# A change to a kernel

A Trainium2 kernel in Tile for eight cores. Each change is traced through the code before it is run; then its result is given, and at the end why.

## The inputs

From the reference program:

~~~python
D_MODEL = 2048
BATCH = 1
SEQ = 512
DEPTH = 1
GRID_W = 64
CTX_LEN = 256
EPS = 1e-6
N_MOD = 6
M_HEADS = 4
M_HEAD_DIM = 256
M_WIDTH = M_HEADS * M_HEAD_DIM
M_CHUNK = 64
M_GATES = 4 * M_HEADS
M_COLS = 4 * M_WIDTH + M_GATES
CV_WIDTH = D_MODEL - M_WIDTH
CV_KSIZE = 31
CV_COLS = 2 * CV_WIDTH
D_MIX = M_WIDTH + CV_WIDTH
N_COLS = M_COLS + CV_COLS
PEER_HEADS = 8
PEER_NKEYS = 128
PEER_EXPERTS = PEER_NKEYS * PEER_NKEYS
PEER_QDIM = 256
PEER_HALF = PEER_QDIM // 2
PEER_TOPK = 16
PEER_BLOCK = 128
kernel_name = 'hybrid_mlstm_conformer_peer_dit'
_drawn_inputs = setup_float32
def setup_float32(seed: int = 0) -> dict:
    key = jax.random.key(0)
    ks = jax.random.split(key, 24)
    D = D_MODEL
    def nrm(k, shape, s):
        return jax.random.normal(k, shape, jnp.float32) * s
    gate_base = jnp.concatenate([jnp.zeros((M_HEADS,), jnp.float32), jnp.linspace(3.0, 6.0, M_HEADS, dtype=jnp.float32),
                                 jnp.zeros((M_HEADS,), jnp.float32), jnp.linspace(3.0, 6.0, M_HEADS, dtype=jnp.float32)])
    return {
        'x': nrm(ks[0], (BATCH, SEQ, D), 1.0),
        'c': nrm(ks[1], (BATCH, D), 1.0),
        'ctx': nrm(ks[2], (BATCH, CTX_LEN, D), 1.0),
        'c_ctx': nrm(ks[3], (D,), 1.0),
        'w_mod': nrm(ks[4], (DEPTH, D, N_MOD * D), 0.5 * D ** -0.5),
        'b_mod': nrm(ks[5], (DEPTH, N_MOD * D), 0.02),
        'g_mix': 1.0 + nrm(ks[6], (DEPTH, D), 0.02),
        'g_ffn': 1.0 + nrm(ks[7], (DEPTH, D), 0.02),
        'w_in': nrm(ks[8], (DEPTH, D, N_COLS), D ** -0.5),
        'b_gate': gate_base + nrm(ks[9], (DEPTH, M_GATES), 0.1),
        'g_mhn': 1.0 + nrm(ks[10], (DEPTH, M_WIDTH), 0.02),
        'conv_w': nrm(ks[11], (DEPTH, CV_KSIZE, CV_WIDTH), CV_KSIZE ** -0.5),
        'conv_b': nrm(ks[12], (DEPTH, CV_WIDTH), 0.02),
        'cn_g': 1.0 + nrm(ks[13], (DEPTH, CV_WIDTH), 0.02),
        'cn_b': nrm(ks[14], (DEPTH, CV_WIDTH), 0.02),
        'w_out': nrm(ks[15], (DEPTH, D_MIX, D), D_MIX ** -0.5),
        'w_query': nrm(ks[16], (DEPTH, D, PEER_HEADS * PEER_QDIM), D ** -0.5),
        'sub_keys': nrm(ks[17], (DEPTH, 2, PEER_NKEYS, PEER_HALF), PEER_HALF ** -0.5),
        'u_emb': nrm(ks[18], (DEPTH, PEER_EXPERTS, D), D ** -0.5),
        'v_emb': nrm(ks[19], (DEPTH, PEER_EXPERTS, D), 1.0),
        'g_final': 1.0 + nrm(ks[20], (D,), 0.02),
    }
def setup_float32(seed=0):
    import zlib
    import numpy as np
    out = dict(_drawn_inputs(seed))
    spreads = {}
    factors = {'g_mix': 3.34,
     'g_mhn': 67.899,
     'conv_b': 4.159,
     'cn_g': 56.284,
     'cn_b': 60.404,
     'g_final': 23.435,
     'g_ffn': 11.752}
    for name, (base, spread) in spreads.items():
        noise = np.random.default_rng([zlib.crc32(name.encode()), seed]).standard_normal(out[name].shape)
        drawn = base * np.exp(spread * noise) if base else spread * noise
        out[name] = __import__('jax').numpy.asarray(drawn.astype(out[name].dtype))
    for name, factor in factors.items():
        out[name] = (out[name] * factor).astype(out[name].dtype)
    return out
def setup_inputs():
    return {k: jnp.asarray(v).astype(jnp.bfloat16) for k, v in setup_float32(0).items()}
~~~

## The kernel

This version passes the check below. Parts that the changes do not touch are left out, as marked.

~~~python
import ml_dtypes
import numpy as np
import concourse.bass as bass
import concourse.tile as tile
from concourse import mybir
from concourse.kernels.custom_comms.mesh import (
    tile_mesh_allgather_device,
    tile_mesh_alltoall_device,
    tile_mesh_einops_device,
)
BF = mybir.dt.bfloat16
F32 = mybir.dt.float32
U32 = mybir.dt.uint32
ACT = mybir.ActivationFunctionType
OP = mybir.AluOpType
GROUPS = [list(range(8))]
EPS = 1e-6
BIG = 1e30
POOL = 190 * 1024
ALL8 = ("core_a", "core_b", "hbm")
ET = mybir.EngineType
def input_shard_spec():
    return {
        "w_out": (None, None, ALL8),
        "w_query": (None, None, ALL8),
        "u_emb": (None, ALL8, None),
        "v_emb": (None, ALL8, None),
        "b_gate": (None, None),
    }
def tables():
    ident = np.eye(128, dtype=np.float32)
    iota = np.tile(np.arange(128, dtype=np.float32)[None, :], (128, 1))
# ... lines 33 to 42 left out
def kernel(tc: tile.TileContext, ins: dict, outs: list) -> None:
# ... lines 44 to 55 left out
    def ag(o, i, pat, stream=None, **sizes):
        tile_mesh_allgather_device(tc, o, i, pat, sizes=sizes or None, replica_groups=GROUPS, stream=stream)
    def a2a(o, i, pat, stream=None, **sizes):
        tile_mesh_alltoall_device(tc, o, i, pat, sizes=sizes or None, replica_groups=GROUPS, stream=stream)
    from contextlib import ExitStack
    with ExitStack() as es:
        cp = es.enter_context(tc.sbuf_pool(name="cp", bufs=1))
        pp = es.enter_context(tc.psum_pool(name="pp", bufs=1))
        es.enter_context(tc.manual_schedule(engines={ET.PE, ET.DVE, ET.Activation, ET.SP}))
        dp = es.enter_context(tc.tile_pool(name="dp", bufs=1, space=bass.MemoryType.DRAM))
        size_of = {BF: 2, F32: 4, U32: 4}
        holes = [(0, POOL)]
        placed = {}
        def alloc(n, top=False):
            cand = [h for h in holes if h[1] - h[0] >= n]
            assert cand, (n, holes, sorted((v[0], v[1], k) for k, v in placed.items() if v[1] > 700))
            h = cand[-1] if top else cand[0]
            holes.remove(h)
            off = h[1] - n if top else h[0]
            rest = (h[0], off) if top else (off + n, h[1])
            if rest[1] > rest[0]:
                holes.append(rest)
            holes.sort()
            return off
        def give(off, n):
            holes.append((off, off + n))
            holes.sort()
            out_ = []
            for a, b in holes:
                if out_ and out_[-1][1] == a:
                    out_[-1] = (out_[-1][0], b)
                else:
                    out_.append((a, b))
            holes[:] = out_
        def T(shape, dt, name, bufs=1, top=False, off=None):
            n = int(np.prod(shape[1:])) * size_of[dt]
            n = (n + 31) // 32 * 32
            if name not in placed:
                placed[name] = (alloc(n * bufs, top) if off is None else off, n * bufs, off is None)
            return cp.tile(shape, dt, name=name, tag=name, bufs=bufs, offset=placed[name][0])
        def free(*names):
            for x in names:
                off, n, own = placed.pop(x)
                if own:
                    give(off, n)
        def after(dma, *insts):
            for x in insts:
                tc.add_manual_dep(
                    dma.ins, x.ins.name,
                    mybir.DependencyInfo(mybir.DependencyClass.Sync, mybir.DependencyReason.SCHED_ONLY),
                    reason="keep the queues free for the exchange",
                )
        def mm(shape=(128, 512), name="mm"):
            return pp.tile(list(shape), F32, name=name, tag="mm", bufs=3)
        def sm(shape=(128, 512), name="sm"):
            return pp.tile(list(shape), F32, name=name, tag="sm", bufs=3)
        def tpb(shape, name="tp"):
            return pp.tile(list(shape), BF, name=name, tag="tp", bufs=2)
        C_GFFN, C_GMHN, C_CB, C_CG, C_CBB, C_BM, C_CW = 0, 2, 4, 5, 6, 7, 15
# ... lines 115 to 117 left out
        def ldrow(t, r0, n, src, eng):
            return eng.dma_start(out=t[r0 : r0 + n, :], in_=src.rearrange("(a p) -> a p", p=128))
        def ld256(name, src):
            w = T([128, 16, 256], BF, name)
            return w, nc.sync.dma_start(out=w[:], in_=src)
        def ld128(name, c0):
            w = T([128, 16, 128], BF, name)
            return w, nc.sync.dma_start(out=w[:], in_=w_in[:, :, bass.ds(c0, 128)])
        def mod_cols(j):
            return w_mod[:, :, bass.ds(pid * 256 + j * 2048, 256)]
# ... lines 128 to 131 left out
        ldrow(rowsD, 0, 16, ins["g_mix"][0], nc.scalar)
        placed["wm1"] = (alloc(8192, True), 8192, True)
        xt = T([128, 6, 2048], BF, "xt", top=True)
        def ldx(p, h):
            hc = slice(h * 1024, h * 1024 + 1024)
            src = ins["x"][0][(p - 1) * 256 : p * 256, hc] if p else ins["ctx"][0][:, hc]
            return nc.sync.dma_start(out=xt[:, 2 * p : 2 * p + 2, hc], in_=src.rearrange("(a p) c -> p a c", p=128))
        ldx(0, 0)
# ... lines 140 to 151 left out
        SH = T([128, 16, 4], BF, "SH")
# ... lines 153 to 160 left out
        for nm, n in (("wk", 4096), ("wvg", 4224), ("wq", 8192), ("wca", 4096), ("wcb", 4096), ("wo", 8192), ("woS", 8192)):
            placed[nm] = (alloc(n), n, True)
        ldx(1, 0)
        wk = T([128, 16, 128], BF, "wk")
        def ldwk(h):
            return nc.sync.dma_start(out=wk[:, h * 8 : h * 8 + 8, :], in_=w_in[:, h * 8 : h * 8 + 8, bass.ds(pid * 128 + 1024, 128)])
# ... lines 167 to 181 left out
        def mod_mm(w):
            ps = sm((128, 2, 4), "mod_ps")
            for a in range(2):
                for k in range(16):
                    nc.tensor.matmul(ps[:, a, :], w[:, k, a * 128 : a * 128 + 128], sil[:, :, k], start=(k == 0), stop=(k == 15))
            return ps
        def mod_own(w, bias, name, between=None):
            ps = mod_mm(w)
            if between:
                between()
            return mod_ev(ps, bias, name)
        def mod_ev(ps, bias, name):
            t = T([128, 2, 2], F32, "modt", bufs=2)
            o = T([128, 2, 2], F32, name)
            nc.vector.tensor_copy(t[:], ps[:, :, 2:4])
            nc.vector.tensor_add(o[:], ps[:, :, 0:2], t[:])
            last[0] = nc.vector.tensor_tensor(o[:], o[:], bias.unsqueeze(2).to_broadcast([128, 2, 2]), op=OP.add)
            return o
        last = [None]
        def cols_d():
            cps_d = tpb([128, 20], "colsD_ps")
            nc.tensor.transpose(cps_d[:], rowsD[:], ident[:20, :20])
            nc.vector.tensor_copy(colsD[:], cps_d[:])
# ... lines 205 to 208 left out
        def xgroup(p, kg, eng):
            i = ngrp[0] = ngrp[0] + 1
            ps = pp.tile([128, 4, 256], BF, name="xps", tag=("tp", "sm")[i % 2], bufs=(2, 3)[i % 2])
            for k in range(4):
                for a in range(2):
                    kk = kg * 4 + k
                    nc.tensor.transpose(ps[:, k, a * 128 : a * 128 + 128], xt[:, 2 * p + a, kk * 128 : kk * 128 + 128], ident[:])
            dst = xT[:, kg * 4 : kg * 4 + 4, p * 256 : p * 256 + 256]
            return nc.scalar.copy(dst, ps[:]) if eng == "a" else nc.vector.tensor_copy(dst, ps[:])
        def stat(tt, h, eng):
            hc = slice(h * 1024, h * 1024 + 1024)
            if eng == "a":
                junk = T([128, 1024], BF, "junk", top=True)
                nc.scalar.activation(junk[:], xt[:, tt, hc], ACT.Square, accum_out=ss[:, tt, h : h + 1])
            else:
                junkv = T([128, 1024], BF, "junkv", top=True)
                return nc.vector.scalar_tensor_tensor(
                    junkv[:], xt[:, tt, hc], 1.0, xt[:, tt, hc], op0=OP.mult, op1=OP.mult, accum_out=ss[:, tt, h : h + 1]
                )
# ... lines 228 to 248 left out
        GROW = (0, 64, 32, 96)
# ... lines 250 to 253 left out
        for d in range(2):
            after(nc.gpsimd.memset(selm[32 * d : 32 * d + 1, d, :], 1.0), have_sc)
        placed["wm0"] = (alloc(8192, True), 8192, True)
        w_sh1, _ = ld256("wm0", mod_cols(0))
        wg = T([128, 16, 16], BF, "wg")
# ... lines 259 to 275 left out
        def sbc(k0, k1, v, n):
            return scol[:, k0:k1, v : v + 1].to_broadcast([128, k1 - k0, n])
        def kscale(c, between=None):
            ks = slice(4 * c, 4 * c + 4)
            ts = []
            for v in (1, 0):
                t = T([128, 4, 128], F32, f"kt{v}", bufs=2)
                nc.vector.tensor_tensor(t[:], wk[:, ks, :], sbc(4 * c, 4 * c + 4, v, 128), op=OP.mult)
                nc.scalar.copy(wkS[:, v, 0, ks, :], t[:])
                ts.append((v, t))
            if between:
                between()
            for v, t in ts:
                nc.vector.tensor_tensor(wkS[:, v, 1, ks, :], t[:], wkS[:, v, 0, ks, :], op=OP.subtract)
        def kmm(c):
            for v in (1, 0):
                s0, n = (256, 512) if v == 0 else (0, 256)
                for k in range(4 * c, 4 * c + 4):
                    for i in range(2):
                        nc.tensor.matmul(kps[v][:, 0:n], wkS[:, v, i, k, :], xT[:, k, s0 : s0 + n], start=(k == 0 and i == 0), stop=(k == 15 and i == 1))
        def vscale(v, eng):
            eng.tensor_tensor(wvS[:, v, :, 0:128], wvg[:, :, 0:128], sbc(0, 16, v, 128), op=OP.mult)
            gtmp = T([128, 16, 4], F32, "gtmp", bufs=2)
            eng.tensor_tensor(gtmp[:], wvg[:, :, 128:132], sbc(0, 16, v, 4), op=OP.mult)
            eng.tensor_copy(wvS[:, v, :, 128:132], gtmp[:])
            eng.tensor_tensor(wvS[:, v, :, 132:136], gtmp[:], wvS[:, v, :, 128:132], op=OP.subtract)
        def qscale(k0, k1):
            for k in range(k0, k1):
                nc.scalar.activation(wqS[:, 0, k, :], wq[:, k, :], ACT.Copy, scale=scol[:, k, 0:1])
                nc.vector.scalar_tensor_tensor(wqS[:, 1, k, :], wq[:, k, :], scol[:, k, 0:1], wqS[:, 0, k, :], op0=OP.mult, op1=OP.subtract)
# ... lines 306 to 322 left out
        def mod_sh():
            m_sh.append(mod_own(w_sh1, colsD[:, 16:18], "m_sh1"))
# ... lines 325 to 344 left out
        def vmm(b):
            ps = vps[b] = mm((128, 3, 136), "vps")
            for j in range(3):
                tt = b * 3 + j
                for k in range(16):
                    nc.tensor.matmul(ps[:, j, :], xT[:, k, tt * 128 : tt * 128 + 128], wvS[:, int(tt < 2), k, :], start=(k == 0), stop=(k == 15))
        vmm(1)
        qscale(0, 8)
        for j in range(4):
            nc.gpsimd.tensor_copy(wgz[:, :, GROW[j] : GROW[j] + 1], wvg[:, :, 128 + j : 129 + j])
        free("kt0", "kt1", "gtmp")
        Rbc = T([128, 768], F32, "Rbc")
        Ro = T([128, 256], F32, "Ro")
        Rq = T([128, 256], F32, "Rq")
        def bcast_rows(dst_ps, col):
            nc.tensor.matmul(dst_ps, col.to_broadcast([128, 128]), identf[:], start=True, stop=True)
# ... lines 361 to 366 left out
        nc.vector.tensor_scalar(Rq[:], Ro[:], 1.0 / 16, None, op0=OP.mult)
        free("xt", "junk", "junkv", "wm1", "sg", "silf", "scall")
        KT = T([128, 2, 2, 768], BF, "KT")
        QT = T([128, 2, 2, 256], BF, "QT")
        V = T([128, 6, 257], BF, "V")
# ... lines 372 to 378 left out
        def bias_cols(w, ct, name):
            ps = sm((128, 4), "bps")
            for k in range(16):
                nc.tensor.matmul(ps[:], w[:, k, ct * 128 : ct * 128 + 128], SH[:, k, :], start=(k == 0), stop=(k == 15))
            b = T([128, 2], F32, name)
            tmp = T([128, 2], F32, "btmp", bufs=2)
            nc.vector.tensor_copy(tmp[:], ps[:, 2:4])
            nc.vector.tensor_add(b[:], ps[:, 0:2], tmp[:])
            return b
        def evac_hl(ps, n, R, bias, hi_dst, lo_dst):
            t = T([128, 512], F32, "evt", bufs=3)
            nc.vector.tensor_tensor(t[:, 0:n], ps, R, op=OP.mult)
            nc.scalar.activation(hi_dst, t[:, 0:n], ACT.Identity, bias=bias)
            nc.vector.scalar_tensor_tensor(lo_dst, t[:, 0:n], bias, hi_dst, op0=OP.add, op1=OP.subtract)
# ... lines 393 to 397 left out
        w_late[2], _ = ld256("wm2", mod_cols(2))
        k_off = placed["wkS"][0]
        KTo = T([128, 2, 768], BF, "KTo", off=k_off + 0)
        Vo = T([128, 6, 128], BF, "Vo", off=k_off + 3072)
        kb = bias_cols(wk, 0, "kb")
        for v in range(2):
            s0, n = (256, 512) if v == 0 else (0, 256)
            evac_hl(kps[v][:, 0:n], n, Rbc[:, s0 : s0 + n], kb[:, v : v + 1], KTo[:, 0, s0 : s0 + n], KTo[:, 1, s0 : s0 + n])
        nc.gpsimd.tensor_tensor(wcaS[:], wca[:], sbc(0, 16, 0, 128), op=OP.mult)
        kd = dp.tile([8, 128, 2, 768], BF, name="kd", tag="kd")
# ... lines 408 to 415 left out
        after(nc.gpsimd.memset(gt[:], 0.0), have_sh)
        irow = T([64, 768], F32, "irow", off=k_off + 4608)
        frow = T([64, 768], F32, "frow", off=k_off + 7680)
        lf = T([64, 768], F32, "lf", off=k_off + 10752)
        Bc = T([64, 768], F32, "Bc")
        after(nc.gpsimd.memset(Bc[:], 0.0), have_sh)
# ... lines 422 to 452 left out
        def qproj(ct):
            qb = bias_cols(wq, ct, f"qb{ct}")
            nc.vector.tensor_scalar(qb[:], qb[:], 1.0 / 16, None, op0=OP.mult)
            ps = mm()
            for i in range(32):
                nc.tensor.matmul(ps[:, 0:256], wqS[:, i % 2, i // 2, ct * 128 : ct * 128 + 128], xT[:, i // 2, own], start=(i == 0), stop=(i == 31))
            qst.append((ps, qb))
        def qevac(ct):
            ps, qb = qst[ct]
            evac_hl(ps[:, 0:256], 256, Rq[:], qb[:, 0:1], QT[:, 0, ct, :], QT[:, 1, ct, :])
# ... lines 463 to 472 left out
        for tt in range(6):
            v = 1 if tt < 2 else 0
            vin = nc.vector.scalar_tensor_tensor(Vo[:, tt, :], vps[tt // 3][:, tt % 3, 0:128], rt[:, tt : tt + 1], vb[:, v, :], op0=OP.mult, op1=OP.add)
        qevac(0)
        nc.scalar.activation(lf[:], lf[:], ACT.Ln, bias=1.0)
        qproj(1)
        free("wm0")
        w_late[3], d = ld256("wm3", mod_cols(3))
        after(d, vin)
# ... lines 482 to 484 left out
        vd = dp.tile([8, 128, 6, 128], BF, name="vd", tag="vd")
# ... lines 486 to 489 left out
        def scan(dst, src, o0, o1):
            nc.vector.tensor_tensor_scan(dst[0:1, :], src[0:1, :], src[0:1, :], 0.0, op0=o0, op1=o1)
            a, b = slice(0, 256), slice(256, 768)
            nc.vector.tensor_tensor_scan(
                dst[32:33, a][:, ::-1], src[32:33, a][:, ::-1], src[32:33, a][:, ::-1], 0.0, op0=o0, op1=o1
            )
            nc.vector.tensor_tensor_scan(
                dst[32:33, b][:, ::-1], src[32:33, b][:, ::-1], src[32:33, b][:, ::-1], dst[32:33, 0:1], op0=o0, op1=o1
            )
# ... lines 499 to 517 left out
        m_sh2 = mod_own(w_late[3], cols[:, C_BM + 2 : C_BM + 4], "m_sh2")
        free("wm2", "wm3")
        sh2a = T([128, 8, 2], F32, "sh2a")
        ag(sh2a[:], m_sh2[:, :, 0], "R p c -> S p R c", "a")
# ... lines 522 to 525 left out
        def taps(j0, j1):
            for j in range(j0, j1):
                nc.tensor.matmul(cps[:].rearrange("p (a b) -> p a b", a=8), diag[:, j, :], upad[:, :, j : j + 64], start=(j == 0), stop=(j == 30))
# ... lines 529 to 541 left out
        nc.scalar.activation(emx[:], ecol_ps[:], ACT.Exp, scale=-1.0)
        free("m_sh1", "wk", "wvg", "wg", "wgz", "KTo", "Vo", "gt", "frow", "lf", "Bc", "vb")
        free("irow", "Mo", "exo", "selm", "Rq", "Rbc", "wq", "wca", "wcb", "wkS", "wvS", "wqS", "wcaS", "wcbS")
        give(placed["xT"][0], placed["xT"][1])
        uT_off = alloc(64 * 1024)
        un_off = alloc(12 * 1024)
        for j in (4, 5):
# ... lines 549 to 559 left out
        def fetch(gate=None):
            i = len(uns)
            if i < 16:
                if 3 <= i < 6:
                    un = T([128, 2048], BF, f"un{i}", off=uT_off + (i + 3) * 4096)
                elif 6 <= i < 10:
                    un = T([128, 2048], BF, f"un{i}", off=uT_off + (i + 6) * 4096)
                else:
                    un = T([128, 2048], BF, "un", bufs=3, off=un_off)
                d = nc.sync.dma_start(out=un[:], in_=u_e[i * 128 : i * 128 + 128, :])
                if gate:
                    after(d, gate)
                uns.append(un)
        def fill(n, act_only=False):
            for _ in range(n):
                i = len(uts)
                if i == 16:
                    return
                un = uns[i]
                uT = T([128, 16, 128], BF, f"uT{i}", off=uT_off + i * 4096)
                for kk in range(2):
                    ps = tpb([128, 8, 128])
                    for k in range(8):
                        nc.tensor.transpose(ps[:, k, :], un[:, (kk * 8 + k) * 128 : (kk * 8 + k + 1) * 128], ident[:])
                    if kk == 0 and not act_only:
                        nc.vector.tensor_copy(uT[:, 0:8, :], ps[:])
                    else:
                        nc.scalar.copy(uT[:, kk * 8 : kk * 8 + 8, :], ps[:])
                uts.append(uT)
                if len(uts) > 10:
                    fetch()
        def oproj(ct):
            ob = bias_cols(wo, ct, f"ob{ct}")
            ps = mm()
            for k in range(16):
                nc.tensor.matmul(ps[:, 0:256], woS[:, k, ct * 128 : ct * 128 + 128], xT[:, k, own], start=(k == 0), stop=(k == 15))
            t = T([128, 512], F32, "evt", bufs=3)
            nc.vector.tensor_tensor(t[:, 0:256], ps[:, 0:256], Ro[:], op=OP.mult)
            nc.scalar.activation(so[:, ct, :], t[:, 0:256], ACT.Sigmoid, bias=ob[:, 0:1])
        W = T([128, 2, 6, 256], F32, "W", off=uT_off + 48 * 1024)
        Ssb = T([128, 6, 256], F32, "Ssb", off=uT_off + 42 * 1024)
        Pb = T([128, 2, 6, 256], BF, "Pb", off=uT_off + 36 * 1024)
        def wcalc(st):
            for d in range(2):
                if st < 2:
                    nc.scalar.activation(W[:, d, st, :], Mb[:, d, :], ACT.Exp, scale=-1.0, bias=acol[:, st, d : d + 1])
                else:
                    nc.vector.scalar_tensor_tensor(
                        W[:, d, st, :], Mb[:, d, :], acol[:, st, d : d + 1], mask[:, d, st - 2, :], op0=OP.subtract, op1=OP.max
                    )
                    nc.scalar.activation(W[:, d, st, :], W[:, d, st, :], ACT.Exp, scale=-1.0)
        for st in (2, 0, 1, 3):
            wcalc(st)
        y = T([128, 2, 512], F32, "y", off=uT_off + 60 * 1024)
        cbias = cols[:, C_CB : C_CB + 1]
        nc.scalar.activation(y[:, 0, :], cps[:], ACT.Identity, bias=cbias)
# ... lines 616 to 618 left out
        def scores_qk(st):
            ps = mm()
            i = 0
            for a, b in ((0, 0), (1, 0), (0, 1)):
                for dt in range(2):
                    nc.tensor.matmul(ps[:, 0:256], KT[:, a, dt, st * 128 : st * 128 + 128], QT[:, b, dt, :], start=(i == 0), stop=(i == 5))
                    i += 1
            nc.scalar.copy(Ssb[:, st, :], ps[:, 0:256])
        m_sc2 = mod_own(w_late[4], cols[:, C_BM + 4 : C_BM + 6], "m_sc2")
        m_ga2 = mod_own(w_late[5], cols[:, C_BM + 6 : C_BM + 8], "m_ga2")
        free("wm4", "wm5")
        gs2 = T([128, 2], F32, "gs2")
        nc.vector.scalar_tensor_tensor(gs2[:], m_sc2[:, :, 0], 1.0, cols[:, C_GFFN : C_GFFN + 2], op0=OP.add, op1=OP.mult)
# ... lines 632 to 656 left out
        def rpow(x, eps, n):
            nc.gpsimd.tensor_scalar(x, x, eps, None, op0=OP.add)
            nc.gpsimd.tensor_tensor(x, x, mhalf[:, 0:n], op=OP.pow)
        def numer(d):
            for t2 in range(2):
                ps = nps[d, t2] = mm((128, 257), "nps")
                for st in range(6):
                    nc.tensor.matmul(ps[:], Pb[:, d, st, t2 * 128 : t2 * 128 + 128], V[:, st, :], start=(st == 0), stop=(st == 5))
        def numer_ev(d):
            for t2 in range(2):
# ... lines 667 to 670 left out
                if d == 0:
                    nc.vector.tensor_scalar(hfs[t2][:], ps[:, 0:256], di, None, op0=OP.mult)
                else:
                    nc.vector.scalar_tensor_tensor(hfs[t2][:], ps[:, 0:256], di, hfs[t2][:], op0=OP.mult, op1=OP.add)
                    hj = T([128, 256], BF, "hj", bufs=2)
                    nc.scalar.activation(hj[:], hfs[t2][:], ACT.Square, accum_out=hss[:, t2 : t2 + 1])
                    rpow(hss[:, t2 : t2 + 1], 256 * EPS, 1)
        def hi_lo(src, n, name):
            hl = T([128, 2, n], BF, name)
            nc.vector.tensor_copy(hl[:, 0, :], src)
            nc.vector.tensor_tensor(hl[:, 1, :], src, hl[:, 0, :], op=OP.subtract)
            return hl
        def bcast_hl(dst_ps, hl, c):
            for i in range(2):
                nc.tensor.matmul(dst_ps, hl[:, i, c : c + 1].to_broadcast([128, 128]), ident[:], start=(i == 0), stop=(i == 1))
        def pb(d):
            for st in range(6):
                nc.vector.tensor_mul(Pb[:, d, st, :], Ssb[:, st, :], W[:, d, st, :])
# ... lines 689 to 716 left out
        g_cv = nc.vector.tensor_mul(cvT[:], y[:, 0, :], y[:, 1, :])
        placed.pop("xT")
        h2_off = placed.pop("wo")[0]
        placed.pop("woS")
        free("Ro", "evt")
        free("W", "Ssb", "Pb", "KT", "QT", "mask", "diag", "Mb", "upad")
        ag(cvall[:], cvT[:], "R p t -> S p R t", "c")
        fill(1, act_only=True)
        hT_ps = pp.tile([128, 2, 256], BF, name="hT_ps", tag="mm", bufs=3)
# ... lines 726 to 748 left out
        nc.vector.tensor_copy(skT[:], sk_ps[:])
        free("dinv", "hss", "hf0", "hf1", "hj", "hn", "mT")
        free("V", "so")
        ops_ = [mm(name="x1_ps") for _ in range(2)]
        def oproj_mm(ct, k0, k1):
            for kt in range(k0, k1):
                rhs = cvall[:, kt, :] if kt < 8 else mall[:, (kt - 8) // 2 * 2 : (kt - 8) // 2 * 2 + 2, kt % 2, :]
                nc.tensor.matmul(ops_[ct][:], wout[:, (kt + 8) % 16, ct * 128 : ct * 128 + 128], rhs, start=(kt == 0), stop=(kt == 15))
        fill(2)
# ... lines 758 to 760 left out
        sq2_ps = sm((128, 2, 4), "sq2_ps")
        h2 = T([128, 2, 8, 512], BF, "h2", off=h2_off)
        sqs, x1gs = [], []
        for ct in range(2):
            oproj_mm(ct, 8, 16)
            nc.vector.scalar_tensor_tensor(x1T[:, ct, :], ops_[ct][:], m_ga1[:, ct, 0:1], xd[:, ct, :], op0=OP.mult, op1=OP.add)
            sq = T([128, 512], BF, "sq", bufs=2)
            x1g = T([128, 512], BF, "h2o", bufs=2)
            if ct:
                nc.scalar.activation(sq[:], x1T[:, ct, :], ACT.Square)
            g_x1 = nc.scalar.activation(x1g[:], x1T[:, ct, :], ACT.Copy, scale=gs2[:, ct : ct + 1])
            if not ct:
                nc.scalar.activation(sq[:], x1T[:, ct, :], ACT.Square)
                ag(h2[:, ct, :, :], x1g[:], "R p t -> S p R t", f"h{ct}")
            sqs.append(sq)
            x1gs.append(x1g)
        for ct in range(2):
            for tt in range(4):
                nc.tensor.matmul(sq2_ps[:, ct, tt : tt + 1], sqs[ct][:, tt * 128 : tt * 128 + 128], ones_b[:], start=True, stop=True)
        sqo = T([128, 8], F32, "sqo")
        nc.vector.tensor_copy(sqo[:], sq2_ps[:].rearrange("p a b -> p (a b)"))
        sqa = T([128, 16, 4], F32, "sqa")
        ag(sqa[:].rearrange("p (r c) t -> p r (c t)", r=8), sqo[:], "R p f -> S p R f", "h")
        ag(h2[:, 1, :, :], x1gs[1][:], "R p t -> S p R t", "h1")
        for _ in range(3):
            fetch(g_x1)
        fill(2)
        sh2h = hi_lo(sh2a[:].rearrange("p r c -> p (r c)"), 16, "sh2h")
        qb_ps = sm((128, 2, 2), "qb_ps")
        for q in range(2):
            for k in range(16):
                nc.tensor.matmul(qb_ps[:, q, :], wq2[:, k, q * 128 : q * 128 + 128], sh2h[:, :, k], start=(k == 0), stop=(k == 15))
        qbt = T([128, 2, 2], F32, "qbt")
        qb = T([128, 2], F32, "qb")
        nc.vector.tensor_copy(qbt[:], qb_ps[:])
        nc.vector.tensor_add(qb[:], qbt[:, :, 0], qbt[:, :, 1])
        free("yb", "y", "csto", "csta", "cst", "crs", "cvT", "xo")
        ga2 = T([128, 256], F32, "ga2")
        x1o = T([128, 4, 256], F32, "x1o")
        x1t = T([128, 4, 256], F32, "x1t")
        gao = T([16, 256], F32, "gao")
        def x1_exchange():
            for tt in range(4):
                ps = sm((128, 256), "x1ps")
                for ct in range(2):
                    nc.tensor.transpose(ps[:, ct * 128 : ct * 128 + 128], x1T[:, ct, tt * 128 : tt * 128 + 128], identf[:])
                if tt < 3:
                    nc.scalar.copy(x1t[:, tt, :], ps[:])
            return ps
        def x1_exchange2(ps):
            nc.scalar.copy(x1t[:, 3, :], ps[:])
            ga_ps = sm((16, 2, 128), "ga_ps")
            for a in range(2):
                nc.tensor.matmul(ga_ps[:, a, :], m_ga2[:, a, 0:1].to_broadcast([128, 16]), identf[:], start=True, stop=True)
            nc.scalar.copy(gao[:], ga_ps[:].rearrange("p a b -> p (a b)"))
            a2a(x1o[:], x1t[:], "R (S t) a f -> S (R t) a f", "c")
            ag(ga2[:], gao[:], "R t f -> S (R t) f", "c")
        r2 = T([128, 4], F32, "r2")
        nc.vector.tensor_reduce(r2[:], sqa[:].rearrange("p r t -> p t r"), axis=mybir.AxisListType.X, op=OP.add)
        rpow(r2[:], 2048 * EPS, 4)
        r2h = hi_lo(r2[:], 4, "r2h")
        x1ps3 = x1_exchange()
        r2_ps = sm((128, 4, 128), "r2_ps")
        for tt in range(4):
            bcast_hl(r2_ps[:, tt, :], r2h, tt)
        R2 = T([128, 512], F32, "R2")
        nc.vector.tensor_copy(R2[:], r2_ps[:].rearrange("p a b -> p (a b)"))
        free("xd", "wout", "mall", "cvall")
        gact = T([128, 16, 512], BF, "gact")
        G = [T([128, 8, 16, 16], BF, f"G{tt}") for tt in range(4)]
        def h2k(j):
            return h2[:, j // 8, j % 8, :]
        def kof(j):
            return (j % 8) * 2 + j // 8
        qT = T([128, 2, 512], BF, "qT")
        qps = [mm(name="qps"), mm(name="qps")]
        def qmm(j):
            for q in (1, 0):
                nc.tensor.matmul(qps[q][:], wq2[:, kof(j), q * 128 : q * 128 + 128], h2k(j), start=(j == 0), stop=(j == 15))
        def hscale(j):
            t = T([128, 512], F32, "h2t" if j % 4 < 3 else "h2u", bufs=3 if j % 4 < 3 else 1)
            (nc.gpsimd if j % 4 == 3 else nc.vector).tensor_tensor(t[:], h2k(j), R2[:], op=OP.mult)
            nc.scalar.activation(h2k(j), t[:], ACT.Identity, bias=sh2a[:, j % 8, j // 8 : j // 8 + 1])
        s4 = T([128, 4, 2, 128], F32, "s4")
        def scores(tt):
            ps = sm((128, 2, 128), "s_ps")
            for q in range(2):
                nc.tensor.matmul(ps[:, q, :], qT[:, q, tt * 128 : tt * 128 + 128], skT[:, q, :], start=True, stop=True)
            nc.scalar.copy(s4[:, tt, :, :], ps[:])
        for j in range(16):
            qmm(j)
        for j in range(13):
            hscale(j)
        for q in (1, 0):
            t = T([128, 512], F32, "h2t", bufs=3)
            nc.vector.tensor_tensor(t[:], qps[q][:], R2[:], op=OP.mult)
            nc.scalar.activation(qT[:, q, :], t[:], ACT.Identity, bias=qb[:, q : q + 1])
        scores(0)
        for j in range(13, 16):
            hscale(j)
        free("wq2", "h2t", "h2u", "h2o", "sq", "x1T")
        iota = T([128, 128], BF, "iota")
        nc.gpsimd.dma_start(out=iota[:], in_=t_iota[:, :])
        blk = T([128, 128], F32, "blk")
        nc.sync.dma_start(out=blk[:], in_=t_blk[:, :])
        gfb = T([128, 256], BF, "gfb")
        gsrc = ins["g_final"][:].rearrange("(g f) -> g f", g=8)
        for g in range(8):
            nc.sync.dma_start(out=gfb[g * 16 : g * 16 + 16, :], in_=gsrc[g : g + 1, :].to_broadcast([16, 256]))
        for nm, n in (("Q", 8192), ("Qr", 8192), ("Ew", 4096), ("P1", 4096)):
            placed[nm] = (alloc(n), n, True)
        st_ = {}
        def topk(tt):
            s = s4[:, tt, :, :]
            top = T([128, 2, 16], F32, "top", bufs=2)
            sw = T([128, 2, 128], F32, "sw", bufs=2)
            for q in (1, 0):
                nc.vector.max(out=top[:, q, 0:8], in_=s[:, q, :])
                nc.vector.match_replace(out=sw[:, q, :], in_to_replace=top[:, q, 0:8], in_values=s[:, q, :], imm_value=-BIG)
                nc.vector.max(out=top[:, q, 8:16], in_=sw[:, q, :])
            nm = T([128, 2], F32, "nm", bufs=2)
            nc.vector.tensor_scalar(nm[:], top[:, :, 0], -1.0, None, op0=OP.mult)
            E = T([128, 128], BF, "E", bufs=2)
            nc.scalar.activation(E[:], s[:, 1, :], ACT.Exp, bias=nm[:, 1:2])
            w1 = T([128, 16], F32, "w1", bufs=2)
            nc.scalar.activation(w1[:], top[:, 0, :], ACT.Exp, bias=nm[:, 0:1])
            cand = T([128, 16, 16], F32, "cand", bufs=2)
            t2b = top[:, 1, :].unsqueeze(1).to_broadcast([128, 16, 16])
            nc.vector.tensor_tensor(cand[:], top[:, 0, :].unsqueeze(2).to_broadcast([128, 16, 16]), t2b, op=OP.add)
            best = T([128, 16], F32, "best", bufs=2)
            cw = T([128, 256], F32, "cw", bufs=2)
            cf = cand[:].rearrange("p a b -> p (a b)")
            nc.vector.max(out=best[:, 0:8], in_=cf)
            nc.vector.match_replace(out=cw[:], in_to_replace=best[:, 0:8], in_values=cf, imm_value=-BIG)
            nc.vector.max(out=best[:, 8:16], in_=cw[:])
            nmx = T([128, 1], F32, "nmx", bufs=2)
            nc.vector.tensor_scalar(nmx[:], best[:, 0:1], -1.0, None, op0=OP.mult)
            Z = T([128, 1], F32, "Z", bufs=2)
            ej = T([128, 16], F32, "ej", bufs=2)
            nc.scalar.activation(ej[:], best[:], ACT.Exp, bias=nmx[:], accum_out=Z[:])
            ix = T([128, 16], U32, "ix", bufs=2)
            for e in range(2):
                nc.vector.max_index(out=ix[:, e * 8 : e * 8 + 8], in_max=top[:, 0, e * 8 : e * 8 + 8], in_values=s[:, 0, :])
            ixf = T([128, 16], F32, "ixf", bufs=2)
            nc.vector.tensor_copy(ixf[:], ix[:])
            thr = T([128, 16], F32, "thr", bufs=2)
            nc.vector.tensor_scalar(cw[:], cf, best[:, 15:16], BIG, op0=OP.is_lt, op1=OP.mult)
            cw3 = cw[:].rearrange("p (a b) -> p a b", a=16)
            nc.vector.tensor_tensor(cw3, cw3, t2b, op=OP.add)
            nc.vector.tensor_reduce(thr[:], cw3, axis=mybir.AxisListType.X, op=OP.min)
            nc.vector.reciprocal(Z[:], Z[:])
            w1b = T([128, 16], BF, "w1b", bufs=2)
            nc.vector.tensor_scalar(w1b[:], w1[:], Z[:], None, op0=OP.mult)
            Ew = T([128, 16, 128], BF, "Ew")
            nc.gpsimd.tensor_tensor(
                Ew[:], E[:].unsqueeze(1).to_broadcast([128, 16, 128]), w1b[:].unsqueeze(2).to_broadcast([128, 16, 128]), op=OP.mult
            )
            Q = T([128, 16, 128], BF, "Q", bufs=2)
            nc.vector.tensor_tensor(
                Q[:], s[:, 1, :].unsqueeze(1).to_broadcast([128, 16, 128]), thr[:].unsqueeze(2).to_broadcast([128, 16, 128]), op=OP.is_ge
            )
            nc.vector.tensor_tensor(Q[:], Q[:], Ew[:], op=OP.mult)
            Qr = T([128, 16, 128], BF, "Qr", bufs=2)
            a2a(Qr[:], Q[:], "R (S t) a j -> S (R a) t j", "q")
            st_[tt] = [ixf, Qr]
        def index_exchange(tt):
            scT_ps = sm((16, 128), "scT_ps")
            nc.tensor.transpose(scT_ps[:], st_[tt][0][:], identf[:])
            scT = T([16, 128], BF, "scT", bufs=2)
            nc.scalar.copy(scT[:], scT_ps[:])
            sr = T([128, 16], BF, "sr", bufs=2)
            a2a(sr[:], scT[:].rearrange("p (s t) -> p s t", s=8), "R a S t -> S (R a) t", "q")
            st_[tt].append(sr)
        def onehot(tt):
            P1 = T([128, 16, 128], BF, "P1")
            nc.vector.tensor_tensor(
                P1[:], iota[:].unsqueeze(1).to_broadcast([128, 16, 128]), st_[tt][2][:].unsqueeze(2).to_broadcast([128, 16, 128]), op=OP.is_equal
            )
            st_[tt].append(P1)
        def gates_out(tt):
            _, Qr, _, P1 = st_[tt]
            Gs = T([128, 8, 16, 16], BF, "Gs")
            for g in range(4):
                ps = sm((128, 4, 128), "g_ps")
                for u in range(4):
                    nc.tensor.matmul(ps[:, u, :], Qr[:, g * 4 + u, :], P1[:, g * 4 + u, :], start=True, stop=True)
                dst = Gs[:, :, :, g * 4 : g * 4 + 4].rearrange("p s i t -> p (s i) t")
                src = ps[:].rearrange("p t i -> p i t")
                if g % 2:
                    nc.vector.tensor_copy(dst, src)
                else:
                    nc.scalar.copy(dst, src)
            a2a(G[tt][:].rearrange("p r i t -> p r (i t)"), Gs[:].rearrange("p s i t -> p s (i t)"), "R p S f -> S p R f", "g")
        v_e = ins["v_emb"][0].rearrange("(i p) d -> p i d", p=128)
        vts = {}
        def ffn1(i):
            fill(1, act_only=True)
            ps = mm()
            for j in range(16):
                nc.tensor.matmul(ps[:], uts[i][:, kof(j), :], h2k(j), start=(j == 0), stop=(j == 15))
            g = nc.scalar.activation(gact[:, i, :], ps[:], ACT.Gelu)
            while len(uns) == 16 and len(vts) < V_AT.get(i, 0):
                ldv(g)
        V_AT = {5: 2, 7: 4, 9: 6, 10: 8, 11: 10, 12: 12, 13: 14, 15: 16}
        def ldv(gate):
            a = len(vts)
            v2 = T([128, 2, 2048], BF, f"v{a}", off=uT_off + a * 4096)
            after(nc.sync.dma_start(out=v2[:], in_=v_e[:, a : a + 2, :]), gate)
            vts[a], vts[a + 1] = v2[:, 0, :], v2[:, 1, :]
        topk(0)
        acts = {}
        def make_act(tt, groups):
            if tt not in acts:
                acts[tt] = T([128, 16, 128], BF, "act", bufs=2, off=un_off)
            for g in groups:
                gi = slice(4 * g, 4 * g + 4)
                nc.vector.tensor_tensor(
                    acts[tt][:, gi, :].rearrange("p i (r t) -> p i r t", r=8),
                    gact[:, gi, tt * 128 : tt * 128 + 128].rearrange("p i (r t) -> p i r t", r=8),
                    G[tt][:, :, gi, :].rearrange("p r i t -> p i r t"), op=OP.mult,
                )
        plan = {
            0: [lambda: x1_exchange2(x1ps3), lambda: free("x1t", "gao"), lambda: scores(1)],
            1: [lambda: index_exchange(0), lambda: topk(1), lambda: scores(2)], 2: [lambda: scores(3)], 3: [lambda: onehot(0)],
            4: [lambda: gates_out(0), lambda: index_exchange(1), lambda: topk(2)], 6: [lambda: onehot(1)],
            7: [lambda: gates_out(1), lambda: index_exchange(2), lambda: topk(3)], 9: [lambda: onehot(2)],
            10: [lambda: gates_out(2), lambda: index_exchange(3)], 12: [lambda: onehot(3)], 13: [lambda: gates_out(3), lambda: make_act(0, range(2))],
            14: [lambda: make_act(0, (2,))], 15: [lambda: make_act(0, (3,))],
        }
        for i in range(16):
            ffn1(i)
            for f in plan.get(i, ()):
                f()
        free("qT", "s4", "sw", "cand", "cw", "Q", "Ew", "h2")
        give(h2_off, 16 * 1024)
        fin = {}
        def finish(tt):
            rs = fin[tt]
            yf = T([128, 256], F32, "yf", bufs=2)
            nc.vector.tensor_mul(yf[:], rs[:], ga2[:])
            nc.vector.tensor_add(yf[:], yf[:], x1o[:, tt, :])
            fss = T([128, 1], F32, "fss", bufs=2)
            fj = T([128, 256], BF, "fj", bufs=2)
            nc.vector.scalar_tensor_tensor(fj[:], yf[:], 1.0, yf[:], op0=OP.mult, op1=OP.mult, accum_out=fss[:])
            fps = sm((128, 1), "fps")
            nc.tensor.matmul(fps[:], blk[:], fss[:], start=True, stop=True)
            fr = T([128, 1], F32, "fr", bufs=2)
            nc.vector.tensor_scalar(fr[:], fps[:], 1.0 / 2048, EPS, op0=OP.mult, op1=OP.add)
            nc.gpsimd.tensor_tensor(fr[:], fr[:], mhalf[:, 0:1], op=OP.pow)
            ob = T([128, 256], BF, "obf", bufs=2)
            nc.vector.scalar_tensor_tensor(ob[:], yf[:], fr[:], gfb[:], op0=OP.mult, op1=OP.mult)
            oa = T([128, 2048], BF, "oa", bufs=2)
            ag(oa[:].rearrange("p (g f) -> p g f", g=8), ob[:], "R (g t) f -> S (R t) g f", "o", t=16)
            nc.sync.dma_start(out=out[tt * 128 : tt * 128 + 128, :], in_=oa[:])
        for tt in range(4):
            rs = T([128, 256], BF, "rs", bufs=2)
            for c in range(4):
                po = T([128, 2, 256], BF, "po", bufs=4)
                ps = mm()
                for i in range(16):
                    nc.tensor.matmul(ps[:], acts[tt][:, i, :], vts[i][:, c * 512 : c * 512 + 512], start=(i == 0), stop=(i == 15))
                pof = po[:].rearrange("p a b -> p (a b)")
                nc.scalar.copy(pof, ps[:])
                tile_mesh_einops_device(
                    tc, rs[c * 32 : c * 32 + 32, :], po[:], reduce="R (S t) g f -> S (g t) f", op=OP.add,
                    replica_groups=GROUPS, stream=f"r{c % 2}",
                )
                if c == 1 and tt < 3:
                    make_act(tt + 1, range(4))
                if c == 2 and tt:
                    finish(tt - 1)
            fin[tt] = rs
        finish(3)
~~~

## The check

Each version is built for the chip and then run in the instruction-level simulator with its race detector on. The run must end, and the outputs must be finite and agree with the reference within bounds. A version can fail by a data race, a semaphore race, a deadlock, NaN or inf, wrong values, a read of memory that it has not written, or a refusal by the build. The simulator fills memory that was never written with NaN and refuses most reads of bytes that still belong to an earlier tile. Tile gives a tile its slot at its first write; tiles of one tag take their slots in the order in which the code first writes them, while other ready work may be reordered; a deadlock over slots is found when the kernel is built.

## Change 1, to the kernel above

~~~diff
--- before.py
+++ after.py
@@ -961,10 +961,10 @@
             g = nc.scalar.activation(gact[:, i, :], ps[:], ACT.Gelu)
             while len(uns) == 16 and len(vts) < V_AT.get(i, 0):
                 ldv(g)
-        V_AT = {5: 2, 7: 4, 9: 6, 10: 8, 11: 10, 12: 12, 13: 14, 15: 16}
+        V_AT = {6: 2, 7: 4, 8: 6, 9: 8, 10: 10, 12: 14, 13: 16}
         def ldv(gate):
-            a = len(vts)
-            v2 = T([128, 2, 2048], BF, f"v{a}", off=uT_off + a * 4096)
+            a = (0, 2, 4, 6, 8, 14, 10, 12)[len(vts) // 2]
+            v2 = T([128, 2, 2048], BF, f"v{a}", off=placed["Q"][0] if a == 14 else uT_off + a * 4096)
             after(nc.sync.dma_start(out=v2[:], in_=v_e[:, a : a + 2, :]), gate)
             vts[a], vts[a + 1] = v2[:, 0, :], v2[:, 1, :]
         topk(0)
@@ -983,15 +983,15 @@
             0: [lambda: x1_exchange2(x1ps3), lambda: free("x1t", "gao"), lambda: scores(1)],
             1: [lambda: index_exchange(0), lambda: topk(1), lambda: scores(2)], 2: [lambda: scores(3)], 3: [lambda: onehot(0)],
             4: [lambda: gates_out(0), lambda: index_exchange(1), lambda: topk(2)], 6: [lambda: onehot(1)],
-            7: [lambda: gates_out(1), lambda: index_exchange(2), lambda: topk(3)], 9: [lambda: onehot(2)],
-            10: [lambda: gates_out(2), lambda: index_exchange(3)], 12: [lambda: onehot(3)], 13: [lambda: gates_out(3), lambda: make_act(0, range(2))],
-            14: [lambda: make_act(0, (2,))], 15: [lambda: make_act(0, (3,))],
+            7: [lambda: gates_out(1), lambda: index_exchange(2), lambda: topk(3)], 9: [lambda: index_exchange(3), lambda: onehot(2)],
+            10: [lambda: gates_out(2), lambda: make_act(0, range(2))], 11: [lambda: onehot(3), lambda: make_act(0, (2,))], 13: [lambda: gates_out(3)],
+            15: [lambda: make_act(0, (3,))],
         }
         for i in range(16):
             ffn1(i)
             for f in plan.get(i, ()):
                 f()
-        free("qT", "s4", "sw", "cand", "cw", "Q", "Ew", "h2")
+        free("qT", "s4", "sw", "cand", "cw", "Ew", "h2")
         give(h2_off, 16 * 1024)
         fin = {}
         def finish(tt):
~~~

### Trace

1. The diff in order.
 - `V_AT` becomes {6: 2, 7: 4, 8: 6, 9: 8, 10: 10, 12: 14, 13: 16}. It touches the SP loads of v and their Gelu gates.
 - `ldv` takes `a` from (0, 2, 4, 6, 8, 14, 10, 12). The pair 14 goes to `placed["Q"][0]`, the others stay at `uT_off + a * 4096`.
 - `plan` moves `index_exchange(3)` from 10 to 9, ahead of `onehot(2)`, and `onehot(3)` from 12 to 11. The first pieces of `make_act(0, ...)` move from 13 and 14 to 10 and 11. Tags: `scT`, `sr`, `P1`, `act`, `sm`.
 - The final `free` no longer lists "Q". This changes the hole list for `rs`, `po`, `yf`, `oa` and the rest.

2. Load order and keys. Suppose 16 `uns` exist by trip 6.
 - Trip 6: len 0 gives a=0. Trip 7: len 2, a=2. Trip 8: a=4. Trip 9: a=6. Trip 10: a=8, len 10.
 - Trip 11 gets 0, so nothing is loaded. Trip 12: len 10 gives index 5, a=14; len 12 gives index 6, a=10. Trip 13: len 14 gives index 7, a=12, len 16.
 - The keys are 0..9, 14, 15, 10..13, all sixteen. The final matmul reads `vts[i]` by key, so each v block still pairs with `acts[tt][:, i, :]`. If `uns` fills later than trip 6, the `while` catches up in the same order.

3. Does a v block overwrite a live uT? v2 is 2*2048*2 = 8192 bytes, two uT places. v0 lands on uT0 and uT1. v6 lands on uT6 and uT7 at trip 9, v8 on 8 and 9 at trip 10, v10 on 10 and 11 at trip 12, v12 on 12 and 13 at trip 13. Each load is traced after `ffn1` has issued the matmuls reading those uT, and `after(..., gate)` ties it to a Gelu whose PSUM input comes from a later or equal matmul group. The Trainium skill's TensorE page has matmuls complete in program order, so a finished group k implies that groups before k have read their uT. No uT is lost.

4. Early un tiles in the same area: un3..5 sit at places 6..8, un6..9 at 12..15. They were already overlaid by uT6..8 and uT12..15 before `ffn1` read those. Step 3 therefore covers them.

5. v14 on Q. `Q` is [128, 16, 128] BF, 4096 bytes, bufs=2, with `placed["Q"] = (alloc(8192), 8192, True)`. v14 needs exactly 8192. Could `topk` still write Q afterwards? `topk(3)` is in plan entry 7, and v14 is traced in `ffn1(12)`. The last Q writes, slot 0 by tt=2 and slot 1 by tt=3, with their `a2a(Qr[:], Q[:], ...)` reads, are traced at least five trips earlier. The Gelu gate alone does not prove that the exchange has read Q. The order comes from Tile, which tracks write-after-read on the bytes; v14 spans both Q tiles as v0 spans uT0 and uT1. Closed.

6. Does anything later take Q's place? `free("qT", "s4", "sw", "cand", "cw", "Ew", "h2")` does not give back "Q", so `alloc` cannot give those 8192 bytes to `oa` or `po` while v14 is read through the last output tile. Had it stayed in the list, v14 would have been clobbered. This line closes it.

7. Is there space without Q's 8 KiB? New allocations after the loop: `rs` 1024, `po` 4096, `yf` 2048, `fss` 64, `fj` 1024, `fr` 64, `obf` 1024, `oa` 8192; total 17536. Freed: qT 2048, s4 4096, sw 2048, cand 2048, cw 2048, Ew 4096 and the 16384 of h2; total 32768. The largest single piece is 8192, for `oa`. If the 9344 bytes of small ones all fell in h2's hole, 7040 would remain there. First fit takes lower holes first, and the small ones also fit in the 4 KiB pieces. The exact hole addresses depend on omitted allocations, so the map cannot be formed; a refusal needs an unlucky placement and remains a small doubt.

8. `make_act` earlier: are its inputs written? At trip 10 groups 0 and 1 read gact 0..7, and Gelu 7 is long traced. At trip 11 group 2 reads gact 8..11; `ffn1(11)` runs before `plan.get(11)`. Group 3 at trip 15 reads 12..15. `G[0]` comes from `gates_out(0)` at trip 4. All present, and the four groups together cover act 0.

9. The act buffer lies on `un_off`, where un tiles rotate through three slots: 0, 10, 13 in slot 0; 1, 11, 14 in slot 1; 2, 12, 15 in slot 2. Act 0 takes 4096 bytes at slot 0. Is un13 consumed by trip 10? Printed fills before the loop give at least 1+2+2 = 5, and `ffn1` adds one per trip, so after `ffn1(10)` there are min(16, 5+11) = 16 uT. The un13 transposes are traced before `make_act`, and the DVE write waits for them. No fetch remains that could write over act.

10. Exchange tags. `sr` has two slots: sr(3) reuses sr(1)'s, last read by `onehot(1)` at trip 6. sr(2) is in the other slot, so placing `index_exchange(3)` before `onehot(2)` harms neither. scT(3) reuses scT(1)'s, sent at trip 4. ixf(3) exists from trip 7. `st_[3]` becomes [ixf, Qr, sr], then P1 at trip 11, then `gates_out(3)` unpacks four at trip 13.

11. P1 has one slot: `onehot(2)` at 9, matmuls of `gates_out(2)` at 10, `onehot(3)` at 11. The write follows the last reader in trace order. Gs likewise alternates with its exchange.

12. Can in-order queues cycle? DVE at trip 10 runs the gates copies, then act pieces needing G[0]; at trip 11 `onehot(3)` needs sr(3), issued two trips earlier, then gact 8..11. PE's later groups need ACT's Gelu, not these DVE results, until `gates_out(3)`. On SP, v14 waits for Q's exchange from trip 7, which needs nothing traced after v14. All cores run the same stream order. No cycle appears.

13. Weighing: the riskiest access is the v14 load over Q, closed by `topk(3)` being at trip 7 and by "Q" leaving the `free` list. The residue is the hole layout of step 7. The forecast is that the version passes.

Verdict before the run: it passes the check (chance of passing: 82 in 100).

### Result

The version passed the check.

## Why change 1 passed

A near version deadlocked:

~~~text
concourse.bass_interp.DeadlockException: Deadlock detected!
Tile act_3189 (needed by I-3190, InstTensorTensor from kernel.py::977) is waiting for a slot of tag 'act' (without tag= or offset=, a tile's tag is its name) of pool 'cp' (bufs=2); all of that tag's slots are held by act_2896, act_3083.
Tile po_3031 (needed by I-3049, InstTensorCopy from kernel.py::1023) is waiting for a slot of tag 'po' (without tag= or offset=, a tile's tag is its name) of pool 'cp' (bufs=4); live tiles on the bytes of that tag's free slots: v14_2938.
[cut]
~~~

From that version to this one:

~~~diff
--- before.py
+++ after.py
@@ -992,5 +992,5 @@
             for f in plan.get(i, ()):
                 f()
-        free("qT", "s4", "sw", "cand", "cw", "Q", "Ew", "h2")
+        free("qT", "s4", "sw", "cand", "cw", "Ew", "h2")
         give(h2_off, 16 * 1024)
         fin = {}
~~~

The fragile place is the new v tile on Q's bytes: `off=placed["Q"][0] if a == 14`. Pair 14 is 2*2048*2 = 8192 bytes, exactly what `("Q", 8192)` reserved, and every output tile's matmuls read it, through tt=3. `T` with `off=` claims nothing: `free` returns bytes only for the owner name, here "Q". The range therefore stays reserved here as long as "Q" is not freed.

The new list, `free("qT", "s4", "sw", "cand", "cw", "Ew", "h2")`, omits it. The near version still freed "Q", so `alloc` handed part of the range to `po`. The message shows it: `po_3031` finds `live tiles on the bytes of that tag's free slots: v14_2938`. A `po` slot on v14's bytes must wait until v14's last reader, the matmuls of tt=3, while those need act tiles and PSUM that drain only through earlier `po` copies. The wait for `act_3189`, whose two slots are held, is the other visible end of the circle; the message is cut, so the full cycle is likely rather than printed.

The load onto Q itself is safe: the last writes of Q are in `topk(3)`, plan entry 7, five trips before v14 is issued in `ffn1(12)`, and Tile orders the load behind the Q exchanges.

On a chip. No chip run of this version is shown, and a pass in the simulator leaves that open.

The trace in hindsight. Step 6 decided it, with the right line; its consequence for the near version was wrong: "v14 would have been clobbered". Tile makes the first write of a slot over a live tile wait for that tile's last use, so the outcome was a build deadlock, as the message says. Step 7 is otherwise sound in its sum: 1024+4096+2048+64+1024+64+1024+8192 = 17536, and 32768 freed. Its open doubt about hole placement rested on left-out allocations; the pass settles that the tiles fit. Step 5's sizes and step 2's key order agree with the code. Step 12's absence of a cycle is borne out by the build.

To carry over. When a tile is placed with an explicit offset over another name's reservation, check that the owner name is not freed while the new tile still has readers; otherwise a later allocation shares the bytes and can deadlock the build.
